# A change to a kernel

A Trainium2 kernel in raw Bass. Each change is traced through the code before it is run; then its result is given, and at the end why.

## The inputs

From the reference program:

~~~python
D_MODEL = 1024
BATCH = 1
SEQ = 512
DEPTH = 1
CHUNK = 64
GMLP_BLOCK = 128
GMLP_GROUPS = 8
GMLP_WIDTH = D_MODEL
GMLP_GROUP_WIDTH = GMLP_WIDTH // GMLP_GROUPS
HEAD_DIM = 64
N_HEADS = D_MODEL // HEAD_DIM
N_KV_HEADS = 4
WINDOW = 128
WINDOW_CHUNKS = WINDOW // CHUNK
ATTN_WIDTH = N_HEADS * HEAD_DIM
KV_WIDTH = N_KV_HEADS * HEAD_DIM
IN_SPLITS = (GMLP_WIDTH, GMLP_WIDTH, ATTN_WIDTH, KV_WIDTH, KV_WIDTH, D_MODEL, D_MODEL)
IN_WIDTH = sum(IN_SPLITS)
N_GROUPS = 4
EXPERTS_PER_GROUP = 8
N_EXPERTS = N_GROUPS * EXPERTS_PER_GROUP
TOP_K = 2
D_EXPERT = D_MODEL // 2
EPS = 1e-6
NEG_INF = -1e30
kernel_name = "hybrid_gmlp_swa_hmoe_block"
_drawn_inputs = setup_inputs
def setup_inputs(seed: int = 0) -> dict:
    key = jax.random.key(seed)
    ks = jax.random.split(key, 24)
    f32 = jnp.float32
    L = DEPTH
    def nrm(k, shape, scale):
        return jax.random.normal(k, shape, f32) * scale
    return {
        "x": nrm(ks[0], (BATCH, SEQ, D_MODEL), 1.0),
        "norm_mix_g": 1.0 + nrm(ks[1], (L, D_MODEL), 0.02),
        "w_in": nrm(ks[2], (L, D_MODEL, IN_WIDTH), D_MODEL ** -0.5),
        "gate_bias": nrm(ks[3], (L, 2 * D_MODEL), 0.1),
        "gmlp_ln_g": 1.0 + nrm(ks[4], (L, GMLP_WIDTH), 0.02),
        "gmlp_ln_b": nrm(ks[5], (L, GMLP_WIDTH), 0.02),
        "gmlp_w_s": nrm(ks[6], (L, GMLP_GROUPS, GMLP_BLOCK, GMLP_BLOCK), 0.5 * GMLP_BLOCK ** -0.5),
        "gmlp_b_s": 1.0 + nrm(ks[7], (L, GMLP_GROUPS, GMLP_BLOCK), 0.1),
        "attn_sinks": nrm(ks[8], (L, N_HEADS), 0.5),
        "w_branch_a": nrm(ks[9], (L, GMLP_WIDTH, D_MODEL), GMLP_WIDTH ** -0.5),
        "w_branch_b": nrm(ks[10], (L, ATTN_WIDTH, D_MODEL), ATTN_WIDTH ** -0.5),
        "w_out": nrm(ks[11], (L, D_MODEL, D_MODEL), D_MODEL ** -0.5),
        "norm_ffn_g": 1.0 + nrm(ks[12], (L, D_MODEL), 0.02),
        "w_router_group": nrm(ks[13], (L, D_MODEL, N_GROUPS), D_MODEL ** -0.5),
        "b_router_group": nrm(ks[14], (L, N_GROUPS), 0.01),
        "w_router_expert": nrm(ks[15], (L, D_MODEL, N_EXPERTS), D_MODEL ** -0.5),
        "b_router_expert": nrm(ks[16], (L, N_EXPERTS), 0.01),
        "w_gate": nrm(ks[17], (L, N_EXPERTS, D_MODEL, D_EXPERT), D_MODEL ** -0.5),
        "w_up": nrm(ks[18], (L, N_EXPERTS, D_MODEL, D_EXPERT), D_MODEL ** -0.5),
        "w_down": nrm(ks[19], (L, N_EXPERTS, D_EXPERT, D_MODEL), D_EXPERT ** -0.5),
        "norm_final_g": 1.0 + nrm(ks[20], (D_MODEL,), 0.02),
    }
def setup_inputs(seed=0):
    import zlib
    import numpy as np
    out = dict(_drawn_inputs(seed))
    spreads = {}
    factors = {'gmlp_ln_g': 3.913,
     'gmlp_ln_b': 4.912,
     'attn_sinks': 3.509,
     'b_router_group': 4.166,
     'b_router_expert': 3.314,
     'norm_final_g': 2.95}
    for name, (base, spread) in spreads.items():
        noise = np.random.default_rng([zlib.crc32(name.encode()), seed]).standard_normal(out[name].shape)
        drawn = base * np.exp(spread * noise) if base else spread * noise
        out[name] = __import__('jax').numpy.asarray(drawn.astype(out[name].dtype))
    for name, factor in factors.items():
        out[name] = (out[name] * factor).astype(out[name].dtype)
    return out
~~~

## The kernel

This version passes the check below. Parts that the changes do not touch are left out, as marked.

~~~python
from collections import namedtuple
from contextlib import ExitStack
import numpy as np
import concourse.bass as bass
from concourse import mybir
F32 = mybir.dt.float32
F32R = mybir.dt.float32r
BF16 = mybir.dt.bfloat16
F16 = mybir.dt.float16
I32 = mybir.dt.int32
ALU = mybir.AluOpType
ACT = mybir.ActivationFunctionType
AX = mybir.AxisListType
P = 128
# ... lines 15 to 18 left out
def build_block(nc, x, norm_mix_g, w_in, gate_bias, gmlp_ln_g, gmlp_ln_b, gmlp_w_s, gmlp_b_s,
                attn_sinks, w_branch_a, w_branch_b, w_out, norm_ffn_g, w_router_group,
                b_router_group, w_router_expert, b_router_expert, w_gate, w_up, w_down,
                norm_final_g, out):
    _, SEQ, D = x.shape
    TT = SEQ // P
    KT = D // P
# ... lines 26 to 28 left out
    HD = D // H
# ... lines 30 to 33 left out
    NE = w_router_expert.shape[2]
    EPG = NE // NG
    DE = w_gate.shape[3]
    FT = DE // P
# ... lines 38 to 44 left out
    FIXED = 4
    SORTED = NE - FIXED
    LIGHT = 12
    LIGHT_ROWS = ROWS // 2
    HEAVY = SORTED - LIGHT
# ... lines 50 to 60 left out
    ROW_JUMPS = [(p, PLACE_ROW[p] - PLACE_ROW[p - 1] - (ROWS if p <= HEAVY else LIGHT_ROWS)) for p in range(1, SORTED)]
# ... lines 62 to 64 left out
    def at(name, shape, dt, kb):
        return nc.alloc_sbuf_tensor_at(name, shape, dt, offset=base + int(kb * KB))
# ... lines 67 to 79 left out
    gate_bs = at("gate_bs", [P, GROUPS, P], F32, 92)
    branch_a = at("branch_a", [P, KT, SEQ], F32, 80)
    x_tok = at("x_tok", [P, TT, D], F32, 96)
    xn_tok = at("xn_tok", [P, TT, D], F32, 112)
    spT_hi = at("spT_hi", [P, KT, SEQ], F32R, 96)
    spT_lo = at("spT_lo", [P, KT, SEQ], F32R, 112)
    mgT_hi = at("mgT_hi", [P, KT, SEQ], F32R, 96)
    mgT_lo = at("mgT_lo", [P, KT, SEQ], F32R, 112)
    raw = [at(f"raw{b}", [P, 2048], F32, 128 + 8 * b) for b in range(2)]
    whi = [at(f"whi{b}", [P, 2048], F32R, 144 + 8 * b) for b in range(2)]
    wlo = [at(f"wlo{b}", [P, 2048], F32R, 160 + 8 * b) for b in range(2)]
    kT = at("kT", [P, 2, SEQ], F32, 176)
    probs = [at(f"probs{b}", [P, REP, P], F32, 184 + 2 * b) for b in range(2)]
    va_even = at("va_even", [P, TT, KVW], F32, 188)
    probsT = [at(f"probsT{b}", [P, REP, P], F32, 192 + 2 * b) for b in range(2)]
    merged = at("merged", [P, SEQ], F32, 202)
    wsT = at("wsT", [P, GROUPS, P], F32, 198)
    alibi = at("alibi", [P, 2 * REP, P], F32, 202)
    va_odd = at("va_odd", [P, TT - 1, KVW], F32, 206)
    gbuf = [at(f"gbuf{b}", [P, SEQ], F32, 214 + 2 * b) for b in range(2)]
    vec_rows = at("vec_rows", [5 * KT, P], F32, 214)
    ident = at("ident", [P, P], F32, 218)
    small = at("small", [P, 220], F32, 218.5)
    R = [at(f"R{u}", [P, 8 * DE], F32, kb) for u, kb in enumerate((0, 32, 48, 64, 16, 80, 144, 160))]
    first_gate = at("first_gate", [P, 8 * DE], F32, 8)
    ninth = at("ninth", [P, 8 * DE], F32, 112)
    gate_rest = at("gate_rest", [P, 2 * DE], F32, 200)
    first_down = [at(f"first_down{half}", [P, 4 * DE], F32, kb) for half, kb in enumerate((24, 136))]
    hn = at("hn", [P, TT, KT, P], F32, 96)
    hn_lo = at("hn_lo", [P, TT, KT, P], F32R, 96)
    hn_hi = at("hn_hi", [P, TT, KT, P], F32R, 112)
    hg = at("hg", [P, TT, KT, P], F32, 128)
# ... lines 112 to 117 stand in the diff
    ffn_g = at("ffn_g", [P, D], F32, 192)
    w_router = at("w_router", [P, KT, NR], F32, 196)
    squares = at("squares", [P, 512], F32, 216)
    logits = at("logits", [P, TT, NR], F32, 198)
    b_router = at("b_router", [P, NR], F32, 198.5625)
    onehot = at("onehot", [P, TT, 2 * P], F32R, 192)
    onehotT = [at(f"onehotT{b}", [P, SEQ], F32R, kb) for b, kb in enumerate((196, 206))]
# ... lines 125 to 132 stand in the diff
    final_g = at("final_g", [P, D], F32, 208)
    result = at("result", [P, TT, D], F32, 32)
    square_of = at("square_of", [P, 8, 512], F32, 0)
    taken = [0]
    def col(n):
        taken[0] += n
        assert taken[0] <= 220
        return small[:, taken[0] - n:taken[0]]
    mix_g, gate_b, ffn_gT, final_gT, sinks = col(KT), col(2 * KT), col(KT), col(KT), col(2 * REP)
    mean_sq, rstd, root_work = col(TT), col(TT), col(TT)
    ln_stats, ln_mv = col(TT * 12), col(TT * 2)
    neg_max, sink_e, denom = ([col(REP) for _ in range(2)] for _ in range(3))
    eps_col, x_root = col(1), col(TT)
    w_first, w_second, row_both = col(TT), col(TT), col(2 * TT)
    row_first, row_second = row_both[:, 0:TT], row_both[:, TT:2 * TT]
    row_weight = [col(1) for _ in range(2)]
    half_sq = ln_stats[:, 0:2 * TT]
    room = [208.0]
    def temp(name, shape, dt=F32):
        n = int(np.prod(shape[1:])) * (2 if dt == BF16 else 4) / KB
        room[0] += n
        assert room[0] <= 213
        return at(name, shape, dt, room[0] - n)
    em, rank, beyond = (temp(f"route{i}", [P, TT, NE]) for i in range(3))
    sel, cand = (temp(f"route_p{i}", [P, 2, TT, NE]) for i in range(2))
    picked = at("picked", [P, TT, NE], BF16, 205)
    spaced_iota = at("spaced_iota", [P, 2 * P], F32, 204)
    spaced_row = at("spaced_row", [P, NE], BF16, 198.75)
    expert_iota = temp("expert_iota", [P, NE])
    first_row = temp("first_row", [P, NE])
    tiles_ov, scan_a, scan_b, delta, count, place, base_row, cap = (temp(f"route_e{i}", [P, NE]) for i in range(8))
    route_t = temp("route_t", [P, 8 * TT])
    r4 = [route_t[:, i * TT:(i + 1) * TT] for i in range(8)]
# ... lines 166 to 181 left out
    hn_rows = nc.dram_tensor("hn_rows", [SEQ + 1, D], F32, kind="Internal").ap()
    ctx = ExitStack()
    with ctx:
# ... lines 185 to 187 left out
        bank = low_banks + [by_side[:, side, :] for side in range(2)] + high_banks
        def sem(name):
            return ctx.enter_context(nc.semaphore(name))
# ... lines 191 to 254 left out
        va_psum, va_ready = sem("va_psum"), sem("va_ready")
        sv_done, sp_ready = sem("sv_done"), sem("sp_ready")
        alibi_ready, scores_done, scores_read, negmax_ready = (
            sem(n) for n in ("alibi_ready", "scores_done", "scores_read", "negmax_ready"))
        exp_done, probs_ready, turned, probsT_ready = (
            sem(n) for n in ("exp_done", "probs_ready", "turned", "probsT_ready"))
        pv_done, att_ready, merged_ready, h_ready = (
            sem(n) for n in ("pv_done", "att_ready", "merged_ready", "h_ready"))
        dve_step = sem("dve_step")
        hsq_summed, hg_ready, hgT_psum, hgT_a, hgT_b, rstd_ready = (
            sem(n) for n in ("hsq_summed", "hg_ready", "hgT_psum", "hgT_a", "hgT_b", "rstd_ready"))
        hn_hi_ready, hn_lo_ready = sem("hn_hi_ready"), sem("hn_lo_ready")
        router_scaled, logits_done, hgT_c = sem("router_scaled"), sem("logits_done"), sem("hgT_c")
        logits_ready = sem("logits_ready")
        route_sub, route_exp, picked_ready, choices_spread, ranks_done, routed = (
            sem(n) for n in ("route_sub", "route_exp", "picked_ready", "choices_spread", "ranks_done", "routed"))
        slot_loaded = [sem(f"slot_loaded{s}") for s in range(4)]
        up_ahead, down_ahead = sem("up_ahead"), sem("down_ahead")
        over_slot_loaded = [sem(f"over_slot_loaded{s}") for s in range(4)]
        over_pair_free = sem("over_pair_free")
        Line = namedtuple("Line", "row_step onehot_ready pack_done pack_a pack_b gate_done up_done silu_ready rows_ready "
                          "rows_turned actT_ready y_left down_done y_hi_ready y_lo_ready weights_turned "
                          "row_weight_ready onehotT_ready spread_done h_added")
        main = Line(*(sem(name) for name in Line._fields))
        over = Line(*(sem("over_" + name) for name in Line._fields))
        ysq_summed, y_gained, out_stored = sem("ysq_summed"), sem("y_gained"), sem("out_stored")
        final_g_psum, final_g_ready = sem("final_g_psum"), sem("final_g_ready")
        y_mean_ready, y_root_ready = sem("y_mean_ready"), sem("y_root_ready")
        y_rstd_ready, last_spread = sem("y_rstd_ready"), sem("last_spread")
        result_low, result_high = sem("result_low"), sem("result_high")
        ranks_read, first_weights = sem("ranks_read"), sem("first_weights")
        hn_ready, hn_stored, masks_ready = (sem(n) for n in ("hn_ready", "hn_stored", "masks_ready"))
        tokens_summed, row_token_ready, rows_landed = (sem(n) for n in ("tokens_summed", "row_token_ready", "rows_landed"))
        rows_left, rows_right, left_turned, right_turned = (
            sem(n) for n in ("rows_left", "rows_right", "left_turned", "right_turned"))
        ordered, spare_loaded = sem("ordered"), sem("spare_loaded")
        gate_half_done, up_half_done, down_half_done = (sem(f"{name}_half_done") for name in ("gate", "up", "down"))
        last_loaded = [sem(f"last_loaded{c}") for c in range(4)]
        def wait_unit_used(eng, c):
            if c < Q:
                if c % 2 == 0:
                    eng.wait_ge(half_used, c // 2 + 1)
                else:
                    eng.wait_ge(act_tile_done, 4 * (c // 2 + 1))
            elif c < GA:
                eng.wait_ge(act_tile_done, 8 + 2 * (c - Q + 1))
            elif c < WO:
                if (c - GA) % 2 == 0:
                    eng.wait_ge(act_tile_done, 28 + (c - GA) + 2)
                else:
                    eng.wait_ge(dve_tile_done, (c - GA) + 1)
            elif c % 2 == 0:
                eng.wait_ge(half_used, 3 + (c - WO) // 2)
            else:
                eng.wait_ge(dve_tile_done, 16 + 4 * ((c - WO) // 2 + 1))
        PACK_BANKS = (2, 3, 7, 4)
        def packs_done(line, g):
            return 4 * g - 6 if line is main else 4 * g
        SPREAD_BANKS = ((2, 3, 5, 6), (7, 0, 1, 2))
        FINAL = ((0, 0, 2), (0, 1, 3), (0, 2, 0), (0, 3, 1), (1, 0, 7), (1, 1, 4), (1, 2, 5), (1, 3, 6))
        def experts_of(i):
            return 4 if i in QUAD_ROUNDS else 2
        steps = [(i, m, a) for i in range(ITERS) for m in range(3) for a in range(experts_of(i) // 2)]
        step_at = {key: k for k, key in enumerate(steps)}
        STEPS_DONE = len(steps)
        LAST_STEPS = (STEPS_DONE - 2, STEPS_DONE - 1)
        FINAL_TOKENS = ((0, 1), (1, 2), (2, 4))
        LAST_PARTS = ((0, 2, 0, 2), (2, 4, 0, 1), (2, 3, 1, 2), (3, 4, 1, 2))
        assert STEPS_DONE % 4 == 0
        NINTH_FROM, NINTH_TO = 4, 9
        FIRST_LOADED = (48, 32, 32, 48)
        Slot = namedtuple("Slot", "loaded count tiles")
        def slot_of(k):
            return k if k < NINTH_FROM else (k - 1) % 4
        def home(k, s):
            if (k, s) in ((NINTH_FROM, 1), (NINTH_TO, 0)):
                return ninth
            if NINTH_FROM < k < NINTH_TO:
                return R[(2 * k + s - 1) % 8]
            return R[0] if k == NINTH_FROM else R[1] if k == NINTH_TO else R[2 * slot_of(k) + s]
        LOADED = {k: slot_loaded[k] for k in range(4)}
        LOADED |= {4: up_ahead, 5: down_ahead, 6: slot_loaded[0], 7: slot_loaded[2], 8: slot_loaded[3], 9: up_ahead}
        LOADED |= {k: slot_loaded[slot_of(k)] for k in range(10, STEPS_DONE)}
        COUNT = dict(enumerate(FIRST_LOADED)) | {4: 80, 5: 112, 6: 80, 7: 64, 8: 64, 9: 64, 10: 64, 11: 64}
        def slots_of(i, m):
            ks = [step_at[i, m, a] for a in range(experts_of(i) // 2)]
            return [Slot(LOADED[k], sum(COUNT.get(q, 32) for q in range(k + 1) if LOADED[q] is LOADED[k]),
                         (home(k, 0), home(k, 1))) for k in ks]
        def over_slot(j, q, m):
            slot = (3 * q + m) % 4
            return [Slot(over_slot_loaded[slot], 32 * (3 * j + (3 * q + m) // 4 + 1), (R[2 * slot], R[2 * slot + 1]))]
        STEPS = 2 * CHUNKS
        def step_of(n):
            return n // CHUNKS, n % CHUNKS
        block = ctx.enter_context(nc.Block())
        @block.sync
        def _(sp):
            def load_unit(c):
                if c >= 2:
                    sp.wait_ge(hi_split, c - 1)
                    sp.wait_ge(lo_split, c - 1)
                for dst, src in units[c]:
                    sp.dma_start(dst, src).then_inc(unit_loaded[c % 2], 16)
            def flat(w, e):
                return w[0, e].rearrange("(p c) n -> p (c n)", p=P)
            def load_part(k, s, w, e, c0, c1):
                part = slice(c0 * DE, c1 * DE)
# ... lines 362 to 364 left out
            def load_step(slot, w, e0, e1, loaded=slot_loaded):
# ... lines 366 to 389 left out
                    sp.wait_ge(att_ready, STEPS)
                    sp.dma_start(h_tok[:, :, :], x[0].rearrange("(t p) d -> p t d", p=P)).then_inc(x_reloaded, 16)
                    for dst, src in ((ffn_g[:, :], norm_ffn_g[0].partition_broadcast(P)),
                                     (w_router[:, :, 0:NG], w_router_group[0].rearrange("(c p) n -> p c n", p=P)),
                                     (w_router[:, :, NG:NR], w_router_expert[0].rearrange("(c p) n -> p c n", p=P)),
                                     (b_router[:, 0:NG], b_router_group[0].partition_broadcast(P)),
                                     (b_router[:, NG:NR], b_router_expert[0].partition_broadcast(P))):
                        sp.dma_start(dst, src).then_inc(late_loaded, 16)
            sp.wait_ge(ident_made, 2)
            sp.dma_start(hn_rows[0:1, :].rearrange("o (a n) -> (o a) n", n=HD), ident[HD:HD + D // HD, 0:HD]).then_inc(hn_stored, 16)
            wait_unit_used(sp, WO - 2)
            sp.dma_start(first_gate[:, :], flat(w_gate, 0)).then_inc(slot_loaded[0], 16)
            sp.dma_start(first_down[0][:, :], flat(w_down, 0)[:, 0:4 * DE]).then_inc(slot_loaded[2], 16)
            sp.dma_start(R[0][:, 0:4 * DE], flat(w_up, 2)[:, 0:4 * DE]).then_inc(up_ahead, 16)
            load_unit(UNITS - 2)
            wait_unit_used(sp, WO - 1)
            sp.wait_ge(merged_ready, KT)
            load_step(1, w_up, 0, 1)
            load_unit(UNITS - 1)
            sp.dma_start(R[1][:, 0:6 * DE], flat(w_gate, 1)[:, 0:6 * DE]).then_inc(slot_loaded[0], 16)
            sp.dma_start(gate_rest[:, :], flat(w_gate, 1)[:, 6 * DE:8 * DE]).then_inc(slot_loaded[0], 16)
            sp.dma_start(R[1][:, 6 * DE:8 * DE], flat(w_down, 2)[:, 6 * DE:8 * DE]).then_inc(down_ahead, 16)
            sp.dma_start(R[5][:, :], flat(w_down, 1)).then_inc(slot_loaded[2], 16)
            wait_unit_used(sp, UNITS - 2)
            sp.dma_start(R[7][:, 0:4 * DE], flat(w_gate, 3)[:, 0:4 * DE]).then_inc(slot_loaded[3], 16)
            sp.dma_start(ninth[:, 0:4 * DE], flat(w_up, 3)[:, 0:4 * DE]).then_inc(up_ahead, 16)
            sp.wait_ge(dve_tile_done, 24)
            sp.dma_start(R[7][:, 4 * DE:8 * DE], flat(w_gate, 3)[:, 4 * DE:8 * DE]).then_inc(slot_loaded[3], 16)
            sp.dma_start(ninth[:, 4 * DE:8 * DE], flat(w_up, 3)[:, 4 * DE:8 * DE]).then_inc(up_ahead, 16)
            for t in range(TT):
                sp.wait_ge(hn_ready, t + 1)
                sp.dma_start(hn_rows[1 + t * P:1 + (t + 1) * P, :], hn[:, t, :, :].rearrange("p c q -> p (c q)")).then_inc(hn_stored, 16)
            sp.wait_ge(logits_done, TT)
            sp.dma_start(R[6][:, :], flat(w_gate, 2)).then_inc(slot_loaded[3], 16)
            sp.wait_ge(row_token_ready, 2)
            sp.dma_start(first_down[1][:, :], flat(w_down, 0)[:, 4 * DE:8 * DE]).then_inc(spare_loaded, 16)
            def load_overflow():
                sp.wait_ge(routed, 1)
                n_over = sp.value_load(ov_count[0:1, 0:1], min_val=0, max_val=OV_TILES)
                with sp.If(n_over > 0):
                    with sp.Fori(0, OV_PAIRS // 4) as j:
                        for q in range(4):
                            k = 4 * j + q
                            e0 = sp.value_load(ov_expert[0:1, bass.ds(2 * k, 1)], min_val=0, max_val=NE - 1)
                            e1 = sp.value_load(ov_expert[0:1, bass.ds(2 * k + 1, 1)], min_val=0, max_val=NE - 1)
                            sp.wait_ge(over_pair_free, 4 * j + (q + 1))
                            for m, w in enumerate((w_gate, w_up, w_down)):
                                load_step((3 * q + m) % 4, w, e0, e1, over_slot_loaded)
                    sp.wait_ge(over_pair_free, OV_PAIRS + 1)
            DONE = (main.gate_done, main.up_done, main.down_done)
            def ordered_expert(n):
                return sp.value_load(order[0:1, n:n + 1], min_val=0, max_val=NE - 1)
            sp.wait_ge(gate_half_done, 1)
            load_part(4, 0, w_up, 2, 4, 6)
            load_part(5, 0, w_down, 2, 0, 2)
            sp.wait_ge(gate_half_done, 2)
            load_part(4, 0, w_up, 2, 6, 8)
            load_part(5, 0, w_down, 2, 2, 4)
            sp.wait_ge(ordered, 1)
            quad = [ordered_expert(n) for n in range(4)]
            sp.wait_ge(main.gate_done, 1)
            load_part(5, 0, w_down, 2, 4, 6)
            load_part(6, 1, w_gate, quad[1], 0, 4)
            sp.wait_ge(up_half_done, 1)
            load_part(5, 1, w_down, 3, 0, 2)
            load_part(6, 0, w_gate, quad[0], 0, 2)
            sp.wait_ge(up_half_done, 2)
            load_part(5, 1, w_down, 3, 2, 4)
            load_part(6, 0, w_gate, quad[0], 2, 4)
            sp.wait_ge(main.up_done, 1)
            load_part(5, 1, w_down, 3, 4, 8)
# ... lines 461 to 482 left out
            load_part(10, 0, w_down, quad[0], 0, 4)
            load_part(10, 0, w_down, quad[0], 4, 8)
            sp.wait_ge(gate_half_done, 4)
            load_part(10, 1, w_down, quad[1], 0, 4)
            load_part(11, 0, w_down, quad[2], 0, 4)
            load_part(11, 1, w_down, quad[3], 0, 4)
            sp.wait_ge(main.gate_done, 3)
            load_part(10, 1, w_down, quad[1], 4, 8)
            load_part(11, 0, w_down, quad[2], 4, 8)
            load_part(11, 1, w_down, quad[3], 4, 8)
            for i in range(OVER_AT, ITERS):
# ... lines 494 to 497 left out
                for m, w in enumerate((w_gate, w_up, w_down)):
                    for a in range(n_e // 2):
# ... lines 500 to 507 left out
                        for part, (c0, c1, n0, n1) in enumerate(LAST_PARTS):
                            for s in range(4):
                                sp.dma_start(home(LAST_STEPS[s // 2], s % 2)[:, :]
                                             .rearrange("p (a c n) -> p a c n", a=1, c=FT)[:, :, c0:c1, n0 * 512:n1 * 512],
                                             w_down[0, bass.ds(chosen[s], 1), :, :]
# ... lines 513 to 520 left out
        def _(pool):
            pool.memset(ident[:, :], 0.0).then_inc(ident_made, 1)
            pool.wait_ge(ident_made, 1)
            pool.affine_select(out=ident[:, :], in_=ident[:, :], compare_op=ALU.not_equal, fill=1.0, base=0,
                               pattern=[[-1, P]], channel_multiplier=1).then_inc(ident_made, 1)
            pool.iota(dist_i[:, :], pattern=[[-1, P]], base=HD, channel_multiplier=1).then_inc(iota_made, 1)
            pool.wait_ge(att_ready, STEPS)
            pool.iota(row_iota[:, :], pattern=[[1, 2 * P]], base=0, channel_multiplier=0,
                      allow_small_or_imprecise_dtypes=True).then_inc(route_iotas_made, 1)
            pool.iota(expert_iota[:, :], pattern=[[1, NE]], base=0, channel_multiplier=0,
                      allow_small_or_imprecise_dtypes=True).then_inc(route_iotas_made, 1)
            pool.iota(first_row[:, :], pattern=[[ROWS, NE]], base=0, channel_multiplier=0,
                      allow_small_or_imprecise_dtypes=True).then_inc(route_iotas_made, 1)
            pool.iota(ov_iota[:, :], pattern=[[1, NE]], base=0, channel_multiplier=0,
                      allow_small_or_imprecise_dtypes=True).then_inc(route_iotas_made, 1)
            pool.iota(spaced_iota[:, :], pattern=[[int(SPACED), FIXED], [1, ROWS]], base=0, channel_multiplier=0,
                      allow_small_or_imprecise_dtypes=True).then_inc(route_iotas_made, 1)
            pool.iota(spaced_row[:, :], pattern=[[int(SPACED) // P, NE]], base=0, channel_multiplier=0,
                      allow_small_or_imprecise_dtypes=True).then_inc(route_iotas_made, 1)
            pool.memset(all_ones[:, :], 1.0).then_inc(route_iotas_made, 1)
            turns = place_at.rearrange("q (b j) -> q b j", b=RUNS)
            pool.iota(turns[:, :, 0:4], pattern=[[4, RUNS], [1, 4]], base=HEAVY, channel_multiplier=0,
                      allow_small_or_imprecise_dtypes=True).then_inc(route_iotas_made, 1)
            pool.iota(turns[:, :, 4:], pattern=[[HEAVY_RUN, RUNS], [1, HEAVY_RUN]], base=0, channel_multiplier=0,
                      allow_small_or_imprecise_dtypes=True).then_inc(route_iotas_made, 1)
            pool.wait_ge(route_iotas_made, 9)
            pool.affine_select(out=earlier[:, :], in_=all_ones[:, :], compare_op=ALU.is_gt, fill=0.0, base=0,
                               pattern=[[1, P]], channel_multiplier=-1).then_inc(route_iotas_made, 1)
            pool.iota(token_number[:, :], pattern=[[P, TT]], base=1, channel_multiplier=1,
                      allow_small_or_imprecise_dtypes=True).then_inc(route_iotas_made, 1)
            pool.iota(spaced_short[:, :], pattern=[[int(SPACED), FIXED], [1, ROWS]], base=0, channel_multiplier=0,
                      allow_small_or_imprecise_dtypes=True).then_inc(route_iotas_made, 1)
# ... lines 553 to 563 stand in the diff
            for r in range(3):
                fetch_rows(r)
        @block.tensor
        def _(pe):
            def idle_products(n):
                for _ in range(n):
                    pe.matmul(bank[3][:, 0:P], ident[:, :], ident[:, :], start=True, stop=True)
            def turn_x(pair):
                for t in (2 * pair, 2 * pair + 1):
                    pe.wait_ge(x_normed, t + 1)
                    for k in range(WIDE):
                        at_col = k // 2 * 2 * P + t % 2 * P
                        mm = pe.transpose(bank[4 + 2 * pair + k % 2][:, at_col:at_col + P], xn_tok[:, t, k * P:(k + 1) * P], ident[:, :])
                    if t % 2:
                        mm.then_inc(xnT_psum, 1)
                    if pair == 0:
                        idle_products(4 - t)
            pe.wait_ge(ident_made, 2)
            idle_products(14)
            pe.wait_ge(vecs_loaded, 16 * 4)
            pe.transpose(bank[0][:, 0:5 * KT], vec_rows[:, :], ident[0:5 * KT, 0:5 * KT]).then_inc(vecs_psum, 1)
            idle_products(2)
            turn_x(0)
            def three(dst, hi_w, lo_w, hi_x, lo_x, start, stop):
                pe.matmul(dst, hi_w, hi_x, start=start, stop=False)
                pe.matmul(dst, hi_w, lo_x, start=False, stop=False)
                return pe.matmul(dst, lo_w, hi_x, start=False, stop=stop)
            def wide_unit(c, kh, xT_hi, xT_lo, done, before_last=None):
                pe.wait_ge(lo_split, c + 1)
                w_h = whi[c % 2][:, :].rearrange("p (k n) -> p k n", k=WIDE)
                w_l = wlo[c % 2][:, :].rearrange("p (k n) -> p k n", k=WIDE)
                for t in range(TT):
                    if before_last and t == TT - 1:
                        before_last()
# ... lines 598 to 619 left out
            def first_unit():
# ... lines 621 to 623 left out
                def turn_upper(k):
                    for t in range(TT):
                        mm = pe.transpose(bank[4 + k][:, t * P:(t + 1) * P], xn_tok[:, t, (WIDE + k) * P:(WIDE + k + 1) * P],
                                          ident[:, :])
# ... lines 628 to 663 left out
            def attention_slot(s):
                if s < STEPS:
# ... lines 666 to 672 left out
                    for rr in range(2):
                        at_col = rr * 2 * P
                        for side in range(2):
                            rows = slice(side * HD, (side + 1) * HD)
                            for half in range(2):
                                mm = pe.matmul(by_side[half * HD:(half + 1) * HD, side, at_col + lo:at_col + P],
                                               qT[rows, pair * REP + 2 * half + rr, n * HD:(n + 1) * HD],
                                               kT[rows, pair, (n - 1) * HD + lo:(n + 1) * HD], start=True, stop=True)
# ... lines 681 to 692 left out
                if 2 <= s < STEPS + 2:
# ... lines 694 to 698 left out
                    for r in range(REP):
                        mm = pe.transpose(bank[5 + s % 2][0:P if n else HD, r * P:(r + 1) * P], probs[s % 2][:, r, keys], ident[:, :])
                    mm.then_inc(turned, 1)
            for c in range(ZV, Q):
# ... lines 703 to 706 left out
                if c == 1:
                    pe.wait_ge(consts_loaded, 16 * 6)
                    for g in range(GROUPS):
                        mm = pe.transpose(bank[6 + g // 4][:, (g % 4) * P:(g % 4 + 1) * P], ws_nat[:, g, :], ident[:, :])
# ... lines 711 to 714 left out
            for c in range(ZU, GA):
                for m in range(2):
                    g = 2 * (c - ZU) + m
                    act_tile(c, m, 20 + g)
                    if g == 0:
                        pe.wait_ge(wsT_ready, 1)
                        pe.wait_ge(act_tile_read, 20)
                        for j in range(2):
                            for t in range(TT):
                                mm = pe.transpose(bank[6 + j][:, t * P:(t + 1) * P], vaT[:, j, t * P:(t + 1) * P], ident[:, :])
                        mm.then_inc(va_psum, 1)
                        for j in range(2):
                            for t in range(TT - 1):
                                mm = pe.transpose(bank[4 + j][:, t * P:(t + 1) * P],
                                                  vaT[:, j, t * P + HD:(t + 1) * P + HD], ident[:, :])
# ... lines 730 to 760 left out
            def turn_h(t):
# ... lines 762 to 765 left out
                for c in range(KT):
                    mm = pe.transpose(bank[4 + 2 * (t % 2) + c // 4][:, (c % 4) * P:(c % 4 + 1) * P],
                                      h_tok[:, t, c * P:(c + 1) * P], ident[:, :])
# ... lines 769 to 782 left out
            for c in range(WO, UNITS):
                wide_unit(c, c % 2, mgT_hi, mgT_lo, dve_tile_done, turn_first_tiles if c == UNITS - 1 else None)
            pe.wait_ge(router_scaled, 1)
            route(0)
            turn_h(2)
            route(1)
            turn_h(3)
            route(2)
            route(3)
            def keep_warm(n):
                for _ in range(n):
                    pe.matmul(bank[4][:, :], ident[:, :], h_tok[:, 0, 0:512], start=True, stop=True)
            keep_warm(5)
            pe.wait_ge(route_iotas_made, 13)
            pe.wait_ge(picked_ready, 1)
            pe.wait_ge(h_ready, 2 * TT)
            for t in range(TT):
                dst = bank[5][:, t * NE:(t + 1) * NE]
                pe.matmul(dst, all_ones[:, :], spaced_row[:, :], start=True, stop=False)
                for tp in range(t + 1):
                    mm = pe.matmul(dst, earlier[:, :] if tp == t else all_ones[:, :],
                                   picked[:, tp, :], start=False, stop=(tp == t))
            mm.then_inc(ranks_done, 1)
            for t in range(TT):
                mm = pe.matmul(bank[6][:, 0:NE], all_ones[:, :], picked[:, t, :], start=(t == 0), stop=(t == TT - 1))
            mm.then_inc(ranks_done, 1)
            def number_rows(r, b):
                cols = slice(r % 2 * P, (r % 2 + 1) * P)
                for t in range(TT):
                    for k in range(2):
                        pe.wait_ge(masks_ready, 2 * TT * r + 2 * t + k + 1)
                        mm = pe.matmul(bank[b][:, 0:1], masks[:, k, t, cols], token_number[:, t:t + 1],
# ... lines 815 to 823 stand in the diff
                for c in range(KT):
                    for t in range(TT):
                        for part in (hn_hi, hn_lo):
                            mm = pe.matmul(bank[PACK_BANKS[c // 2]][:, (c % 2) * 2 * P:(c % 2 + 1) * 2 * P],
                                           part[:, t, c, :], onehot[:, t, :],
                                           start=(t == 0 and part is hn_hi), stop=(t == TT - 1 and part is hn_lo))
                    if c % 2 == 1:
                        mm.then_inc(line.pack_done, 1)
            def gather_half(n):
                for part in (hn_hi, hn_lo):
                    for t in range(TT):
                        mm = pe.matmul(bank[2 + n][:, :], onehot[:, t, P:2 * P],
                                       part[:, t, 4 * n:4 * n + 4, :].rearrange("p c q -> p (c q)"),
                                       start=(part is hn_hi and t == 0), stop=(part is hn_lo and t == TT - 1))
                mm.then_inc(main.pack_done, 1)
            def turn_gathered(n):
                pe.wait_ge((rows_left, rows_right)[n], 1)
                for c in range(4 * n, 4 * n + 4):
                    mm = pe.transpose(bank[2 + n][:, c % 4 * P:(c % 4 + 1) * P], rows[:, c * P:(c + 1) * P], ident[:, :])
                mm.then_inc((left_turned, right_turned)[n], 1)
            def project(line, slots, side, dst, done, packed=None, half_done=None, part_of=None, gathered=None, finer=False):
                for slot in slots:
                    pe.wait_ge(slot.loaded, slot.count)
                n_e = 2 * len(slots)
                w = P // n_e
                for c in range(KT):
                    if gathered is not None and c % 4 == 0:
                        pe.wait_ge(line.pack_b if c else line.pack_a, gathered)
                    if packed is not None and c % 2 == 0:
                        pe.wait_ge(line.pack_b if c // 2 % 2 else line.pack_a, packed + c // 4)
                    for s in range(n_e):
                        mm = pe.matmul(dst[s * w:(s + 1) * w, :], packT[:, side, c, s * w:(s + 1) * w],
                                       part_of(s, c) if part_of else slots[s // 2].tiles[s % 2][:, c * DE:(c + 1) * DE],
                                       start=(c == 0), stop=(c == KT - 1))
                    if half_done is not None and (c == KT // 2 - 1 or finer and c == KT // 4 - 1):
                        mm.then_inc(half_done, 1)
                mm.then_inc(done, 1)
            def first_gate_part(s, c):
                tile = first_gate if s == 0 else R[1] if c < 6 else gate_rest
                c = c - 6 if tile is gate_rest else c
                return tile[:, c * DE:(c + 1) * DE]
            def turn_weights(line, odd):
                for t in range(TT):
                    mm = pe.transpose(bank[7][:, t * P:(t + 1) * P], weight_a[:, t, odd * P:(odd + 1) * P], ident[:, :])
                mm.then_inc(line.weights_turned, 1)
            def turn_rows(line, i):
                pe.wait_ge(line.rows_ready, i + 1)
                for c in range(FT):
                    mm = pe.transpose(bank[4][:, c * P:(c + 1) * P], act_rows[:, c, :], ident[:, :])
                mm.then_inc(line.rows_turned, 1)
            def project_down(line, slots, i, added, half_done=None):
                pe.wait_ge(line.actT_ready, i + 1)
                for slot in slots:
                    pe.wait_ge(slot.loaded, slot.count)
                n_e = 2 * len(slots)
                w = P // n_e
                dones = line.y_left, line.down_done
                if half_done is not None:
                    if i == 0:
                        pe.wait_ge(spare_loaded, 16)
                    else:
                        pe.wait_ge(line.h_added, added + 1)
                    for c in range(FT):
                        for n in range(2):
                            for s in range(n_e):
                                w_s = slots[s // 2].tiles[s % 2][:, c * D:(c + 1) * D]
                                if i == s == 0:
                                    w_s = first_down[c // 2][:, c % 2 * D:(c % 2 + 1) * D]
                                mm = pe.matmul(bank[5 + n][s * w:(s + 1) * w, :], actT[:, c, s * w:(s + 1) * w],
                                               w_s[:, n * 512:(n + 1) * 512],
                                               start=(c == 0), stop=(c == FT - 1))
                            if c == FT - 1:
                                mm.then_inc(dones[n], 1)
                        if c == FT // 2 - 1:
                            mm.then_inc(half_done, 1)
                    return
                for n, done in enumerate(dones):
                    if added is not None:
                        pe.wait_ge(line.h_added, added + n)
                    for c in range(FT):
                        for s in range(n_e):
                            mm = pe.matmul(bank[5 + n][s * w:(s + 1) * w, :], actT[:, c, s * w:(s + 1) * w],
                                           slots[s // 2].tiles[s % 2][:, c * D + n * 512:c * D + (n + 1) * 512],
                                           start=(c == 0), stop=(c == FT - 1))
                    mm.then_inc(done, 1)
            def project_last_down(slots, part):
                pe.wait_ge(last_loaded[part], 64)
                w = P // 4
                c0, c1, n0, n1 = LAST_PARTS[part]
                for c in range(c0, c1):
                    for n, done in ((0, main.y_left), (1, main.down_done))[n0:n1]:
                        for s in range(4):
                            mm = pe.matmul(bank[5 + n][s * w:(s + 1) * w, :], actT[:, c, s * w:(s + 1) * w],
                                           slots[s // 2].tiles[s % 2][:, c * D + n * 512:c * D + (n + 1) * 512],
                                           start=(c == 0), stop=(c == FT - 1))
                        if c == FT - 1:
# ... lines 920 to 931 left out
            def start_final(j):
                n, t, b = FINAL[j]
                pe.matmul(bank[b][:, :], ident[:, :], h_tok[:, t, n * 512:(n + 1) * 512], start=True, stop=False)
# ... lines 935 to 941 left out
            def fill(n, b=3):
                pe.matmul(bank[b][:, 0:n], ident[:, :], h_tok[:, 0, 0:n], start=True, stop=True)
# ... lines 944 to 1029 left out
            for k in range(KT):
                mm = pe.matmul(bank[1 if k < 4 else 4][:, (k % 4) * P:(k % 4 + 1) * P],
                               final_gT[:, k:k + 1].to_broadcast([P, P]), ident[:, :], start=True, stop=True)
# ... lines 1033 to 1071 left out
        def _(act):
# ... lines 1073 to 1237 left out
            def copy_rows(n):
                act.wait_ge(main.pack_done, n + 1)
                act.activation(rows[:, n * 512:(n + 1) * 512], bank[2 + n][:, :], ACT.Copy).then_inc((rows_left, rows_right)[n], 1)
            def copy_turned(r, n, b):
                act.wait_ge((left_turned, right_turned)[n], r + 1)
# ... lines 1243 to 1342 left out
        def _(dve):
# ... lines 1344 to 1706 left out
            def sort_experts():
# ... lines 1708 to 1710 left out
                then(dve.tensor_tensor(sort_cmp[:, :, :], delta[:, rest].unsqueeze(1).to_broadcast([P, SORTED, SORTED]),
                                       delta[:, rest].unsqueeze(2).to_broadcast([P, SORTED, SORTED]), ALU.is_gt))
                then(dve.tensor_reduce(place[:, rest], sort_cmp[:, :, :], AX.X, ALU.add))
                then(dve.tensor_tensor(order_cmp[:, :, :], place[0:1, rest].unsqueeze(1).to_broadcast([1, SORTED, SORTED]),
                                       place_at[:, 0:SORTED].unsqueeze(2).to_broadcast([1, SORTED, SORTED]), ALU.is_equal))
                then(dve.tensor_tensor(order_cmp[:, :, :], order_cmp[:, :, :],
                                       expert_iota[0:1, rest].unsqueeze(1).to_broadcast([1, SORTED, SORTED]), ALU.mult))
                then(dve.tensor_reduce(ov_id[:, 0:SORTED], order_cmp[:, :, :], AX.X, ALU.add))
                dve.tensor_copy(order[:, 0:SORTED], ov_id[:, 0:SORTED]).then_inc(ordered, 1)
                dve.wait_ge(ordered, 1)
# ... lines 1721 to 1789 left out
            def copy_right(r, b):
                dve.wait_ge(right_turned, r + 1)
# ... lines 1792 to 1895 left out
_INS = ["x", "norm_mix_g", "w_in", "gate_bias", "gmlp_ln_g", "gmlp_ln_b", "gmlp_w_s", "gmlp_b_s",
        "attn_sinks", "w_branch_a", "w_branch_b", "w_out", "norm_ffn_g", "w_router_group",
        "b_router_group", "w_router_expert", "b_router_expert", "w_gate", "w_up", "w_down",
# ... lines 1899 to 1913 left out
~~~

## The check

Each version is built for the chip and then run in the instruction-level simulator with its race detector on. The run must end, and the outputs must be finite and agree with the reference within bounds. A version can fail by a data race, a semaphore race, a deadlock, NaN or inf, wrong values, a read of memory that it has not written, or a refusal by the build. The simulator fills memory that was never written with NaN and refuses most reads of bytes that still belong to an earlier tile. The race detector takes semaphore waits and drains, with what follows from them, as order. Queue order serves between TensorE's matmuls and transposes, except in the row-tile case below; on another engine it does not order a compute instruction's write after an earlier compute instruction's read, whatever the distance. It also counts as data races, when nothing orders them, two engines on one PSUM bank and 32-partition quadrant, reads included; two matmuls from different row tiles of one tiling mode into one bank and quadrant; and two Pool instructions in which different Q7 cores both read or both write the same 16 partitions, the cores being counted from each operand's start partition. A wait on an engine's compute instruction covers its earlier compute instructions. Most reads of SBUF or PSUM bytes last written under another tensor's name are refused, padding included.

## Change 1, to the kernel above

~~~diff
--- before.py
+++ after.py
@@ -112,6 +112,7 @@
     hgT = [at(f"hgT{j}", [P, KT, 2 * P], F32, 144 + 8 * j) for j in range(2)]
     packT = at("packT", [P, 2, KT, P], F32, 128)
     rows = at("rows", [P, KT * P], F32, 132)
+    second_rows = at("second_rows", [P, KT * P], F32, 192)
     y_hi = at("y_hi", [P, D], F32R, 136)
     y_lo = at("y_lo", [P, D], F32R, 140)
     h_tok = at("h_tok", [P, TT, D], F32, 176)
@@ -125,8 +126,8 @@
     silu_g = at("silu_g", [P, DE], F32, 200)
     actT = at("actT", [P, FT, P], F32, 200)
     act_rows = at("act_rows", [P, FT, P], F32, 202)
-    sort_cmp = at("sort_cmp", [P, SORTED, SORTED], F32, 192)
-    order_cmp = at("order_cmp", [1, SORTED, SORTED], F32, 192)
+    sort_cmp = at("sort_cmp", [P, SORTED, SORTED], F32, 196)
+    order_cmp = at("order_cmp", [1, SORTED, SORTED], F32, 196)
     weight_b = at("weight_b", [P, 2 * P], F32, 205)
     row_iota = at("row_iota", [P, 2 * P], F32, 213)
     weight_a = at("weight_a", [P, TT, 2 * P], F32, 214)
@@ -553,11 +554,11 @@
             pool.iota(row_short[:, :], pattern=[[1, P]], base=0, channel_multiplier=0,
                       allow_small_or_imprecise_dtypes=True).then_inc(route_iotas_made, 1)
             def fetch_rows(r):
-                if r:
-                    pool.wait_ge(left_turned, r)
-                    pool.wait_ge(right_turned, r)
+                if r == 2:
+                    pool.wait_ge(left_turned, 1)
+                    pool.wait_ge(right_turned, 1)
                 pool.wait_ge(row_token_ready, r + 1)
-                pool.indirect_dma_start(out=rows[:, :], out_offset=None, in_=hn_rows[:, :],
+                pool.indirect_dma_start(out=(second_rows if r == 1 else rows)[:, :], out_offset=None, in_=hn_rows[:, :],
                                         in_offset=bass.IndirectOffsetOnAxis(ap=row_token[:, r:r + 1], axis=0)
                                         ).then_inc(rows_landed, 16)
             pool.wait_ge(hn_stored, 16 * (TT + 1))
@@ -815,9 +816,10 @@
                                        start=(t == k == 0), stop=(t == TT - 1 and k == 1))
                 mm.then_inc(tokens_summed, 1)
             def turn_fetched(r, n, b):
+                source = second_rows if r == 1 else rows
                 pe.wait_ge(rows_landed, 16 * (r + 1))
                 for c in range(4 * n, 4 * n + 4):
-                    mm = pe.transpose(bank[b][:, c % 4 * P:(c % 4 + 1) * P], rows[:, c * P:(c + 1) * P], ident[:, :])
+                    mm = pe.transpose(bank[b][:, c % 4 * P:(c % 4 + 1) * P], source[:, c * P:(c + 1) * P], ident[:, :])
                 mm.then_inc((left_turned, right_turned)[n], 1)
             def gather_rows(line, g):
                 pe.wait_ge(line.onehot_ready, g)
~~~

### Trace

1. The hunks, in order.
 - Hunk 1 adds `second_rows`, [P, 1024] F32, 4 KiB per partition at 192 to 196 KiB.
 - Hunk 2 moves `sort_cmp` and `order_cmp` from 192 to 196. The size is 28·28·4 = 3136 bytes, so they end at 199.0625 KiB.
 - Hunk 3 alters `fetch_rows`. The waits on `left_turned` and `right_turned` remain only for r = 2, with the value 1; r = 1 has none. Its target becomes `second_rows` for r = 1. The semaphore stays `rows_landed`.
 - Hunk 4 makes `turn_fetched` read `second_rows` for r = 1. Its wait stays `rows_landed` at 16·(r + 1).

2. Hunk 1, who else owns 192 to 196? The printed tenants are `ffn_g` (192 to 196) and `onehot` ([P, 4, 256] F32R, also 192 to 196); the sort buffers have left.
 - `ffn_g` is loaded under `late_loaded` for the normalisation. `pool.wait_ge(hn_stored, 16 * (TT + 1))` precedes every fetch, and each store of `hn` follows `sp.wait_ge(hn_ready, t + 1)`, so all four blocks of `hn` exist before the fetch. That orders the gain if it was read on the way to `hn`; the reading lines are left out.
 - `onehot` must be written after the transposes of `second_rows`. `copy_right(r, b)` on VectorE begins with `dve.wait_ge(right_turned, r + 1)`, and with r = 1 that covers both halves if PE turns left before right. Where the first `onehot` write stands relative to `copy_right(1, ...)` is left out, so this stays unproved.

3. Who writes `second_rows` before its first read? The indirect DMA of r = 1 writes all 128 partitions and all 1024 columns, under that name. `turn_fetched(1, n, b)` reads columns 0 to 511 for n = 0 and 512 to 1023 for n = 1. Source dtype, shape and identity match those of `rows`, so the transposes are legal. No unwritten byte is read, provided the wait really means that r = 1 has landed; step 6 takes that up.

4. Hunk 2, what lies at 196 to 199.0625? Printed: `w_router` (196 to 197.125), `logits` (198 to 198.5625), `b_router` (to 198.703), `spaced_row` (198.75 to 198.8125) and `onehotT[0]` (196 to 198).
 - `spaced_row` is the notable one, since PE reads it in the rank products: `pe.matmul(dst, all_ones[:, :], spaced_row[:, :], start=True, stop=False)`. The counts come from the later products into `bank[6]`, with the second increment of `ranks_done`. If the sort keys in `delta` come from those counts, as their names suggest, the sort follows the reads of `spaced_row`. The lines computing `delta` are left out.
 - `w_router` and `logits` belong to the router products and choices, which come before the sort.
 - `onehotT[0]` serves spreading, which comes after the sort.
 - Tensors in the omitted allocation lines could also lie there; nothing printed shows one. No failure is found here.

5. Hunk 3, the buffers. Fetch 0 writes `rows`, fetch 1 `second_rows`, fetch 2 `rows` again. Does fetch 2 overwrite rows still being read? `left_turned` and `right_turned` at 1 mean that `turn_fetched(0, 0, ...)` and `turn_fetched(0, 1, ...)` have completed. Those are the only readers of `rows` before fetch 2, since r = 1 reads elsewhere. The buffer hazard closes on `pool.wait_ge(right_turned, 1)`.

6. Hunk 3, the semaphore. The removed waits guarded more than the buffer. In the old code fetch 1 was issued only after the turned semaphores reached 1, and PE had passed `pe.wait_ge(rows_landed, 16)` before those transposes. At most one fetch was therefore in flight, and each value of `rows_landed` belonged to one DMA.
 - New trips: r = 0 waits `row_token_ready` 1 and issues (+16). r = 1 waits `row_token_ready` 2 and issues (+16). No printed wait in `fetch_rows` needs fetch 0 to have landed before fetch 1 is issued.
 - The Trainium skill's page on DMA says that a Pool DMA's 16 increments come one from each SDMA engine, that the engines finish independently, and that with two DMAs in flight on one semaphore a wait for the first can pass on early increments of the second. It also says that two DMAs through the same engine are not ordered, so the common Pool queue is no cover.
 - With both in flight, `pe.wait_ge(rows_landed, 16)` in `turn_fetched(0, ...)` can be met by, say, 12 increments of fetch 0 and 4 of fetch 1. PE may then read rows of fetch 0 that have not landed.

7. Could something outside `fetch_rows` hold fetch 1 back until PE has passed its first wait? `row_token_ready` 2 follows from `number_rows(1, ...)` through `tokens_summed`. If PE issued that product after `turn_fetched(0, ...)`, the chain would cover the wait at 16. The PE call order is left out. Two printed facts point the other way: SP waits for `row_token_ready` 2 before loading the second half of `w_down` of expert 0, which round 0 needs, and removing the r = 1 wait gains time only if token numbers 1 are ready before the first rows are turned.

8. The second pair has the same shape. Fetch 2 waits the turned semaphores at 1 where the old code asked for 2, and `row_token_ready` 3. Neither by itself says that fetch 1 has landed, so unless the PE order prevents it, `pe.wait_ge(rows_landed, 32)` in `turn_fetched(1, ...)` can be met by a mix of fetches 1 and 2. If both are in flight, only `rows_landed` at 48 covers a complete set. To escape, PE would have to reach the wait at 32 before enabling fetch 2 as well, through `number_rows(2, ...)`.

9. Does the surrounding code let a wait stand between DMAs in flight on one semaphore? The early loads go the other way. `slot_loaded[0]` is waited at 48 with exactly three loads behind it, `up_ahead` at 80 with five, and the second half of `first_down` has its own `spare_loaded`. `last_loaded` has one semaphore per part. Waits there take the whole sum, or the semaphore is separate. `rows_landed` with intermediate values 16 and 32 departs from that.

10. Hunk 4 and deadlock. Fetches 0 and 1 depend only on row tokens, and fetch 2 on the turning of r = 0. The total of `rows_landed` still reaches 48, so no wait starves. The DMA target and the transposes are ordinary operands; no refusal appears.

11. Ranking. The most direct fault is the shared completion semaphore: two indirect DMAs on `rows_landed` with an intermediate wait that either can satisfy, first at 16 and, unless the PE order prevents it, again at 32. A data race on `second_rows` against `onehot`, or on the moved sort buffers, is possible but rests on lines left out. A pass would need the PE order to keep each fetch behind the previous wait. The forecast is a semaphore race on `rows_landed`.

Verdict before the run: it fails with a semaphore race (chance of passing: 17 in 100).

### Result

The version failed with a semaphore race.

~~~text
SemaphoreRace: PE (I-3559) waits for semaphore $242 rows_landed >= 16, which can be met by Pool (I-1202) (incremented it to 16) and also by Pool (I-1206) (incremented it to 32): on hardware the wait may pass after either.
~~~

## Why change 1 failed

Another version passed the same check. Against the failing version (the hunks that bear on the fault; 3 others are left out):

~~~diff
--- before.py
+++ after.py
@@ -288,7 +288,7 @@
         tokens_summed, row_token_ready, rows_landed = (sem(n) for n in ("tokens_summed", "row_token_ready", "rows_landed"))
         rows_left, rows_right, left_turned, right_turned = (
             sem(n) for n in ("rows_left", "rows_right", "left_turned", "right_turned"))
-        ordered, spare_loaded = sem("ordered"), sem("spare_loaded")
+        ordered, second_landed = sem("ordered"), sem("second_landed")
         gate_half_done, up_half_done, down_half_done = (sem(f"{name}_half_done") for name in ("gate", "up", "down"))
         last_loaded = [sem(f"last_loaded{c}") for c in range(4)]
         def wait_unit_used(eng, c):
@@ -560,7 +560,7 @@
                 pool.wait_ge(row_token_ready, r + 1)
                 pool.indirect_dma_start(out=(second_rows if r == 1 else rows)[:, :], out_offset=None, in_=hn_rows[:, :],
                                         in_offset=bass.IndirectOffsetOnAxis(ap=row_token[:, r:r + 1], axis=0)
-                                        ).then_inc(rows_landed, 16)
+                                        ).then_inc(second_landed if r == 1 else rows_landed, 16)
             pool.wait_ge(hn_stored, 16 * (TT + 1))
             for r in range(3):
                 fetch_rows(r)
@@ -817,7 +817,7 @@
                 mm.then_inc(tokens_summed, 1)
             def turn_fetched(r, n, b):
                 source = second_rows if r == 1 else rows
-                pe.wait_ge(rows_landed, 16 * (r + 1))
+                pe.wait_ge(second_landed if r == 1 else rows_landed, 32 if r == 2 else 16)
                 for c in range(4 * n, 4 * n + 4):
                     mm = pe.transpose(bank[b][:, c % 4 * P:(c % 4 + 1) * P], source[:, c * P:(c + 1) * P], ident[:, :])
                 mm.then_inc((left_turned, right_turned)[n], 1)
~~~

The message names the wait and both increments. In `turn_fetched`, `pe.wait_ge(rows_landed, 16 * (r + 1))` asks for 16 at r = 0. `fetch_rows` raises that one semaphore by 16 for every r. The change limited the turned waits to `if r == 2:`, so the only wait left in `fetch_rows` for r = 1 is `row_token_ready` 2, and nothing makes fetch 1 wait until PE has passed 16 or until fetch 0 has landed. Pool I-1202 takes the semaphore to 16 and I-1206 to 32; either meets PE I-3559. Before, `pool.wait_ge(left_turned, r)` and its right twin held fetch 1 until the first rows were turned, hence until PE had passed.

The deciding rule, from the message and the Trainium skill's DMA page, is that two DMAs in flight may not share a semaphore when a wait is to mean the first alone. A Pool DMA's 16 increments come from 16 engines that finish independently, so early ones of fetch 1 can fill the count while part of `rows` is still stale. A chip may therefore transpose stale rows; the version was not run on one.

The repair cures it: fetch 1 raises `second_landed`, waited at 16. `rows_landed` serves fetches 0 and 2, waited at 16 and 32, and fetch 2 starts only after `left_turned` and `right_turned` reach 1, past the wait at 16.

The trace in hindsight. Step 6 decided it, and the message confirms its pair of increments. Step 2 is false: "The printed tenants are `ffn_g` (192 to 196) and `onehot`" leaves out `probsT`, two buffers of 2048 bytes at 192 and 194. Step 4's "Printed:" list leaves out `wsT`, 4096 bytes at 198 to 202, which the moved sort buffers overlap up to 199.0625. Step 10's "Fetches 0 and 1 depend only on row tokens" is false as well, since `pool.wait_ge(hn_stored, 16 * (TT + 1))` stands before all three fetches. None of these omissions touches the fault.

Step 7 rested on the left-out PE call order and on a guess about the change's purpose; the message settles that no order covers the wait at 16. The second race that step 8 expected, at 32, was not reported, so whether the PE order allows it stays open; the repair rules it out, since fetch 1 no longer raises `rows_landed`. The doubts of steps 2 and 4 about `onehot` and the sort buffers are not touched by the printed hunks of the passing version; if the three left-out hunks keep the placement, its pass settles them, for the simulator only.

To carry over. When a change gives a second DMA its own buffer and drops the wait that held it back, check whether both DMAs still raise one semaphore with an intermediate wait: the dropped wait may have kept the increments apart as well as the bytes.
